# A change to a kernel

A Trainium2 kernel in Tile. Each change is traced through the code before it is run; then its result is given, and at the end why.

## The inputs

From the reference program:

~~~python
D_MODEL = 1024
BATCH = 1
SEQ = 512
DEPTH = 1
D_MIX = D_MODEL
N_HEADS = 8
N_KV_HEADS = 2
HEAD_DIM = 64
D_ATTN = N_HEADS * HEAD_DIM
D_KV = N_KV_HEADS * HEAD_DIM
WINDOW = 128
BLOCK = 128
D_GMLP = D_MIX - D_ATTN
CHUNK = 128
N_GMLP_GROUPS = 8
GMLP_GROUP_DIM = D_GMLP // N_GMLP_GROUPS
D_IN = D_ATTN + 2 * D_KV + 2 * D_GMLP
N_EXPERTS = 16
CAPACITY_FACTOR = 2
D_FF_EXPERT = 2816
EPS = 1e-6
MASK_VALUE = -1e30
kernel_name = "hymba_ec_hybrid_encoder_block"
_drawn_inputs = setup_inputs
def setup_inputs(seed: int = 0) -> dict:
    key = jax.random.key(seed)
    ks = jax.random.split(key, 24)
    nrm = jax.random.normal
    L, D = DEPTH, D_MODEL
    return {
        "x": nrm(ks[0], (BATCH, SEQ, D), jnp.float32),
        "c": nrm(ks[1], (BATCH, D), jnp.float32),
        "w_ada": nrm(ks[2], (L, D, 6 * D), jnp.float32) * (0.5 * D ** -0.5),
        "b_ada": 0.01 * nrm(ks[3], (L, 6 * D), jnp.float32),
        "norm_pre_mix": 1.0 + 0.1 * nrm(ks[4], (L, D), jnp.float32),
        "norm_post_mix": 1.0 + 0.1 * nrm(ks[5], (L, D), jnp.float32),
        "w_in": nrm(ks[6], (L, D, D_IN), jnp.float32) * D ** -0.5,
        "sink": 0.5 * nrm(ks[7], (L, N_HEADS), jnp.float32),
        "sgu_ln_g": 1.0 + 0.1 * nrm(ks[8], (L, D_GMLP), jnp.float32),
        "sgu_ln_b": 0.01 * nrm(ks[9], (L, D_GMLP), jnp.float32),
        "w_s": nrm(ks[10], (L, N_GMLP_GROUPS, CHUNK, CHUNK), jnp.float32) * CHUNK ** -0.5,
        "b_s": 1.0 + 0.1 * nrm(ks[11], (L, N_GMLP_GROUPS, CHUNK), jnp.float32),
        "norm_out_attn": 1.0 + 0.1 * nrm(ks[12], (L, D_ATTN), jnp.float32),
        "norm_out_gmlp": 1.0 + 0.1 * nrm(ks[13], (L, D_GMLP), jnp.float32),
        "w_out": nrm(ks[14], (L, D_MIX, D), jnp.float32) * D_MIX ** -0.5,
        "norm_pre_ffn": 1.0 + 0.1 * nrm(ks[15], (L, D), jnp.float32),
        "norm_post_ffn": 1.0 + 0.1 * nrm(ks[16], (L, D), jnp.float32),
        "w_router": nrm(ks[17], (L, D, N_EXPERTS), jnp.float32) * D ** -0.5,
        "w_gate": nrm(ks[18], (L, N_EXPERTS, D, D_FF_EXPERT), jnp.float32) * D ** -0.5,
        "w_up": nrm(ks[19], (L, N_EXPERTS, D, D_FF_EXPERT), jnp.float32) * D ** -0.5,
        "w_down": nrm(ks[20], (L, N_EXPERTS, D_FF_EXPERT, D), jnp.float32) * D_FF_EXPERT ** -0.5,
    }
def setup_inputs(seed=0):
    import zlib
    import numpy as np
    out = dict(_drawn_inputs(seed))
    spreads = {}
    factors = {'sink': 6.305, 'sgu_ln_b': 17.039}
    for name, (base, spread) in spreads.items():
        noise = np.random.default_rng([zlib.crc32(name.encode()), seed]).standard_normal(out[name].shape)
        drawn = base * np.exp(spread * noise) if base else spread * noise
        out[name] = __import__('jax').numpy.asarray(drawn.astype(out[name].dtype))
    for name, factor in factors.items():
        out[name] = (out[name] * factor).astype(out[name].dtype)
    return out
~~~

## The kernel

This version passes the check below. Parts that the changes do not touch are left out, as marked.

~~~python
from contextlib import ExitStack
import concourse.bass as bass
import concourse.tile as tile
from concourse import mybir
from concourse._compat import with_exitstack
F32 = mybir.dt.float32
F32R = mybir.dt.float32r
BF16 = mybir.dt.bfloat16
I32 = mybir.dt.int32
AF = mybir.ActivationFunctionType
OP = mybir.AluOpType
P = 128
S, D = 512, 1024
NB = S // P
KD = D // P
NH, NKV, HD = 8, 2, 64
DA = NH * HD
DKV = NKV * HD
DG = D - DA
NG = 8
DIN = DA + 2 * DKV + 2 * DG
NE = 16
FF = 2816
# ... lines 24 to 34 stand in the diff
                  sgu_ln_b, w_s, b_s, norm_out_attn, norm_out_gmlp, w_out, norm_pre_ffn,
                  norm_post_ffn, w_router, w_gate, w_up, w_down, out):
    nc = tc.nc
    cp = ctx.enter_context(tc.tile_pool(name="cp", bufs=1))
# ... lines 39 to 46 stand in the diff
        return cp.tile([P] + shape, dt, name=name, tag=f"place{i}")
    def bank(name="b"):
# ... lines 49 to 70 stand in the diff
        for h in range(2):
            t = slot([FF], name="qtr")
            if q == 0:
                a = t[:, :2048].rearrange("p (k s w) -> p k s w", k=8, s=2)
                for k in range(KD):
                    nc.sync.dma_start(a[:, k], ada[:, k, 0:2, h * P:(h + 1) * P])
            else:
                a = t[:, :2048].rearrange("p (k s w) -> p k s w", k=4, s=2)
                for k in range(4):
                    nc.sync.dma_start(a[:, k], ada[:, h * 4 + k, 0:2, q * 256:(q + 1) * 256])
# ... lines 81 to 89 stand in the diff
                          norm_out_attn[0, g * 256:(g + 1) * 256].rearrange("(j d) -> j d", d=HD))
    np1 += 4
    nsink = wk.tile([P, NH], F32, name="nsink")
    nc.sync.dma_start(nsink, sink.to_broadcast([P, NH]))
    wr = cp.tile([P, KD, NE], F32, name="wr")
    nc.sync.dma_start(wr, w_router[0].rearrange("(k p) e -> p k e", p=P))
    sgu = wk.tile([P, 2 * D], F32, name="sgu")
    wsT, lng, lnb = sgu[:, :D].rearrange("p (g t) -> p g t", g=NG), sgu[:, D:D + DG], sgu[:, D + DG:]
    nc.sync.dma_start(lng, sgu_ln_g.to_broadcast([P, DG]))
# ... lines 99 to 126 stand in the diff
        dist, neg = t2k([3 * P]), t2k([3 * P])
        nc.gpsimd.iota(dist, pattern=[[1, 3 * P]], base=-P, channel_multiplier=-1,
                       allow_small_or_imprecise_dtypes=True)
        nc.gpsimd.tensor_scalar(neg, dist, -1.0, 0.0, op0=OP.mult, op1=OP.add)
# ... lines 131 to 137 left out
    def rsqrt(dst, v, n):
        i = rs.tile([P, n], I32, name="rs_i", tag=f"rs_i{n}")
        nc.vector.tensor_scalar(i, v.bitcast(I32), 1, None, op0=OP.logical_shift_right)
        nc.vector.tensor_scalar(i, i, -1.0, float(0x5F3759DF), op0=OP.mult, op1=OP.add)
        h = rs.tile([P, n], F32, name="rs_h", tag=f"rs_h{n}")
        nc.vector.tensor_scalar(h, v, -0.5, None, op0=OP.mult)
        y = i.bitcast(F32)
        t = rs.tile([P, n], F32, name="rs_t", tag=f"rs_t{n}")
        for r in range(3):
            nc.vector.tensor_tensor(t, y, y, op=OP.mult)
            nc.vector.tensor_tensor(t, t, h, op=OP.mult)
            o = dst if r == 2 else rs.tile([P, n], F32, name="rs_y", tag=f"rs_y{n}")
            nc.vector.scalar_tensor_tensor(o, t, 1.5, y, op0=OP.add, op1=OP.mult)
            y = o
    def sumsq(dst, src, junk):
        nc.scalar.activation(junk, src, AF.Square, accum_out=dst)
    def rms(src, n, junk, dst=None):
        parts = src if isinstance(src, list) else [src]
        ss = rs.tile([P, len(parts)], F32, name="ss", tag=f"ss{len(parts)}")
        for i, p in enumerate(parts):
            sumsq(ss[:, i:i + 1], p, junk[:, :p.shape[1]])
        if len(parts) > 1:
            nc.vector.tensor_tensor(ss[:, 0:1], ss[:, 0:1], ss[:, 1:2], op=OP.add)
        v = rs.tile([P, 1], F32, name="vv")
        nc.vector.tensor_scalar(v, ss[:, 0:1], 1.0 / n, EPS, op0=OP.mult, op1=OP.add)
        r = rs.tile([P, 1], F32, name="rr", bufs=4) if dst is None else dst
        rsqrt(r, v, 1)
        return r
    pc = [cp.tile([P, 64], F32, name=f"pc{i}") for i in range(2)]
    def pcol(nm, k, n=1):
        i, r = col[nm]
        return pc[i][:, r + k:r + k + n]
    def param_cols(i, n):
        p = bank("pp")
        nc.tensor.transpose(p[:, :n], prm[:n, i], ident[:n, :n])
        nc.vector.tensor_copy(pc[i][:, :n], p[:, :n])
    param_cols(0, np0)
    cs = cp.tile([P, 8], F32, name="cs")
    nc.scalar.activation(cs, pcol("c", 0, 8), AF.Silu)
    for o in (8, 32):
        nc.vector.tensor_scalar(pcol("ba", o, 8), pcol("ba", o, 8), 1.0, None, op0=OP.add)
    junk = wk.tile([P, D], BF16, name="junk")
# ... lines 180 to 217 stand in the diff
        return pt[:, :n].rearrange("p (q j z) -> p q j z", j=4, z=32)[:, :, :, 0]
    def mod1_cols(q):
# ... lines 220 to 227 stand in the diff
    def mod1_first(k):
        pm = bank("pm")
        for kk in range(0, KD, 2):
            for j in range(4):
# ... lines 232 to 238 stand in the diff
        nc.vector.tensor_tensor(s1[:, k:k + 1], s1[:, k:k + 1], pcol("npm", k), op=OP.mult)
# ... lines 240 to 250 stand in the diff
    def mm3(o, ah, al, bh, bl, start, stop):
        nc.tensor.matmul(o, ah, bh, start=start, stop=False)
        nc.tensor.matmul(o, ah, bl, start=False, stop=False)
        nc.tensor.matmul(o, al, bh, start=False, stop=stop)
    qkp = [bank("qkp") for _ in range(6)]
    def qkv(k):
        w = qtr[k][1]
        wh, wl = wparts()
        vh, vl = wparts()
        split(wh[:, :512].rearrange("p (j g d) -> p g j d", g=2, j=4),
              wl[:, :512].rearrange("p (j g d) -> p g j d", g=2, j=4),
              w[:, :512].rearrange("p (g j d) -> p g j d", g=2, j=4))
        split(vh[:, :256], vl[:, :256], w[:, 512:])
# ... lines 264 to 271 stand in the diff
    modulate(1)
    for q in range(1, 4):
# ... lines 274 to 286 stand in the diff
        nc.scalar.activation(qT[:, m], qkp[m], AF.Copy, scale=-HD ** -0.5)
    v_sb = wk.tile([P, NB, DKV], F32, name="v_sb")
    vT = t2k([S])
    nc.vector.tensor_copy(vT, qkp[5])
    pv = bank("pv")
    for b in range(NB):
        nc.tensor.transpose(pv[:, b * P:(b + 1) * P], vT[:, b * P:(b + 1) * P], ident)
    nc.vector.tensor_copy(v_sb.rearrange("p b d -> p (b d)"), pv)
    vn = place(0, [NB, DG], F32, "vn")
    us = []
    probs, po = {}, {}
    def attn_scores(n, j):
# ... lines 299 to 305 stand in the diff
        for g in range(2):
            h = g * 4 + j
            sp = bank("sp")
            nc.tensor.matmul(sp[:, :w], qT[g * 64:(g + 1) * 64, j, n * P:(n + 1) * P],
                             kT[g * 64:(g + 1) * 64, k0 * P:k1 * P], start=True, stop=True)
            nc.vector.tensor_tensor_reduce(out=pr[:, g, :w], in0=sp[:, :w], in1=bias[:, h, off:off + w],
                                           scale=1.0, scalar=nsink[:, h:h + 1], op0=OP.add, op1=OP.min,
# ... lines 313 to 319 left out
    def attn_out(n, j):
        k0, k1 = max(0, n - 1), min(NB, n + 2)
        w = (k1 - k0) * P
        if j == 0:
            po[n] = bank("po")
        pT = []
        for g in range(2):
            pt = bank("ptr")
            for i in range(k1 - k0):
                nc.tensor.transpose(pt[:, i * P:(i + 1) * P], probs[n, j][:, g, i * P:(i + 1) * P], ident)
            pT.append(t2k([3 * P]))
            if g:
                nc.vector.tensor_copy(pT[g][:, :w], pt[:, :w])
            else:
                nc.scalar.activation(pT[g][:, :w], pt[:, :w], AF.Copy)
        for i in range(k1 - k0):
            for g in range(2):
                nc.tensor.matmul(po[n][g * HD:(g + 1) * HD, j * P:(j + 1) * P], v_sb[:, k0 + i, g * HD:(g + 1) * HD],
                                 pT[g][:, i * P:(i + 1) * P], start=(i == 0), stop=(i == k1 - k0 - 1))
    mix = {}
# ... lines 340 to 344 left out
    va = cp.tile([P, NB], F32, name="va")
    def attn_end(n):
        mh, ml = mix_parts(n, 0)
        nc.scalar.activation(mh, po[n], AF.Copy)
        nc.vector.tensor_tensor(ml, po[n], mh.bitcast(F32), op=OP.subtract)
        sq = t2k([S])
        nc.scalar.activation(sq, po[n], AF.Square)
        p = bank("pva")
# ... lines 353 to 361 stand in the diff
        nc.vector.bn_aggr(mv, st)
        nc.vector.tensor_scalar(mv[:, 1:2], mv[:, 1:2], EPS, None, op0=OP.add)
        r = rs.tile([P, 1], F32, name="rln")
        rsqrt(r, mv[:, 1:2], 1)
        nc.vector.tensor_scalar(v, v, mv[:, 0:1], r, op0=OP.subtract, op1=OP.mult)
        nc.gpsimd.tensor_tensor(v, v, lng, op=OP.mult)
        nc.gpsimd.tensor_tensor(v, v, lnb, op=OP.add)
    def spatial():
        for g in range(0, NG, 2):
            pz = bank("pz")
            for r in range(2):
                nc.tensor.matmul(pz[:, r * 256:(r + 1) * 256], wsT[:, g + r], vn[:, :, (g + r) * 64:(g + r + 1) * 64],
                                 start=True, stop=True)
            for r in range(2):
                u = us[0][:, :, (g + r) * 64:(g + r + 1) * 64]
                nc.vector.scalar_tensor_tensor(u, pz[:, r * 256:(r + 1) * 256].rearrange("p (b c) -> p b c", b=NB),
                                               pcol("bs", g + r), u, op0=OP.add, op1=OP.mult)
    def gmlp(b):
        z = us[0][:, b]
        vg = rs.tile([P, 1], F32, name="vg")
        sumsq(vg, z, junk[:, :DG])
        nc.vector.tensor_scalar(vg, vg, 1.0 / DG, EPS, op0=OP.mult, op1=OP.add)
        nc.vector.tensor_tensor(vg, vg, va[:, b:b + 1], op=OP.mult)
        r = rs.tile([P, 1], F32, name="rr", bufs=4)
        rsqrt(r, vg, 1)
        nc.vector.tensor_scalar(z, z, r, va[:, b:b + 1], op0=OP.mult, op1=OP.mult)
        p = bank("mx")
        for k in range(4):
            nc.tensor.transpose(p[:, k * P:(k + 1) * P], z[:, k * P:(k + 1) * P], ident)
        mh, ml = mix_parts(b, 1)
        nc.scalar.activation(mh, p, AF.Copy)
        nc.vector.tensor_tensor(ml, p, mh.bitcast(F32), op=OP.subtract)
# ... lines 394 to 439 stand in the diff
            for k in range(4):
                kk = i * 4 + k
# ... lines 442 to 498 stand in the diff
                r0 = g * 256 + kk * P
                nc.sync.dma_start(t[g * HD:(g + 1) * HD], w_out[0, r0:r0 + P, :].rearrange("(j d) f -> d j f", d=HD))
        else:
            nc.sync.dma_start(t, rows_of(w_out[0, kk * 256:(kk + 1) * 256, :]))
# ... lines 503 to 527 stand in the diff
            sumsq(ss[:, hf:hf + 1], py[hf], jk[:, cc])
            nc.vector.tensor_tensor(t[:, cc], py[hf], G0[:, cc], op=OP.mult)
        v = rs.tile([P, 1], F32, name="vy")
        nc.vector.tensor_scalar(v, va[:, b:b + 1], EPS * D, ss[:, 0:1], op0=OP.mult, op1=OP.add)
        nc.vector.tensor_scalar(v, v, ss[:, 1:2], 1.0 / D, op0=OP.add, op1=OP.mult)
        r = rs.tile([P, 1], F32, name="rr", bufs=4)
        rsqrt(r, v, 1)
        xb = x_sb[:, b]
        nc.vector.scalar_tensor_tensor(xb, t, r, xb, op0=OP.mult, op1=OP.add)
    def affinity(b):
        xb = x_sb[:, b]
        jk = wk.tile([P, D], BF16, name="jk")
        hT = wk.tile([P, KD, P], F32, name="hT")
        for i in range(2):
            p = bank("ph")
            for k in range(4):
                nc.tensor.transpose(p[:, k * P:(k + 1) * P], xb[:, (i * 4 + k) * P:(i * 4 + k + 1) * P], ident)
            pv = p.rearrange("p (k t) -> p k t", k=4)
            if i:
                nc.vector.tensor_copy(hT[:, 4:8], pv)
            else:
# ... lines 549 to 558 stand in the diff
        sm = rs.tile([P, 1], F32, name="sm")
        nc.scalar.activation(lg, lg, AF.Exp, bias=mx, accum_out=sm)
# ... lines 561 to 588 stand in the diff
        for b in range(NB):
            nc.tensor.transpose(p[:, b * P:(b + 1) * P], afs[:, b, e:e + 1].to_broadcast([P, P]), ident)
        rank = rs.tile([P, NB], F32, name="rank")
        for b in range(NB):
            o = (NB - 1 - b) * P
            nc.vector.scalar_tensor_tensor(scr, p, afs[:, b, e:e + 1], before[:, o:o + S],
                                           op0=OP.subtract, op1=OP.is_gt, accum_out=rank[:, b:b + 1])
        nc.vector.tensor_tensor(oh, iota64.unsqueeze(1).to_broadcast([P, NB, CAP]),
# ... lines 597 to 611 stand in the diff
            nc.tensor.matmul(pgc[:, 0:1], oh2[:, b].rearrange("p a c -> p (a c)"), aff[:, b, e:e + 1],
                             start=(b == 0), stop=(b == NB - 1))
        gc = rs.tile([P, 1], F32, name="gc")
        nc.vector.tensor_copy(gc, pgc[:, 0:1])
        GC[e] = gc
        po = bank("pot")
        for b in range(NB):
            nc.tensor.transpose(po[:, b * P:(b + 1) * P], oh2[:, b].rearrange("p a c -> p (a c)"), ident)
        ot = otb[e % 2]
        nc.scalar.activation(ot, po, AF.Copy)
        OT[e] = ot
    NW = [512, 512, FH - 1024]
    def up_proj(e, w):
        pb = [bank("pf") for _ in range(3)]
        for k in range(KD):
            t = chunk(w[0, e, k * P:(k + 1) * P, :])
            for n in range(3):
                for h in range(2):
                    o = h * FH + n * 512
# ... lines 631 to 640 stand in the diff
            nc.vector.tensor_tensor(hs, pu[n][:, :NW[n]], hs, op=OP.mult)
        hv = hid.rearrange("p (c j) -> p j c", j=NJ)
        for j0 in range(0, NJ, 4):
            n = min(4, NJ - j0)
            p = bank("pht")
# ... lines 646 to 651 stand in the diff
            for q in range(4):
                t = chunk(wd[:, q * FF:(q + 1) * FF])
                o = q * FF
                while o < (q + 1) * FF:
                    j, r = divmod(o, D)
                    dh, c0 = divmod(r, 512)
                    n = min(512 - c0, (q + 1) * FF - o)
                    nc.tensor.matmul(pd[dh * 64:(dh + 1) * 64, c0:c0 + n], hT[:, j, h * CAP:(h + 1) * CAP],
                                     t[:, o - q * FF:o - q * FF + n], start=(h == 0 and j == 0),
                                     stop=(h == 1 and j == NJ - 1))
                    o += n
        nc.vector.tensor_scalar(oe, pd, GC[e], None, op0=OP.mult)
        if e == 0:
            Y.extend(place(i, [2, D], F32, "y") for i in range(2))
        for b in range(NB):
            for dh in range(2):
# ... lines 668 to 692 stand in the diff
_OUTS = [((1, 512, 1024), 'float32')]
def kernel(**inputs):
    import numpy as _np
# ... lines 696 to 701 left out
    for name in _INS:
        a = _np.ascontiguousarray(inputs[name])
        arrays[f"in_{name}_dram"] = a
        args.append(nc.dram_tensor(f"in_{name}_dram", a.shape, _mybir.dt.from_np(a.dtype), kind="ExternalInput").ap())
    for i, (shape, dtype) in enumerate(_OUTS):
        dt = _mybir.dt.from_np(_np.dtype(dtype))
        args.append(nc.dram_tensor(f"out_{i}_dram", shape, dt, kind="ExternalOutput").ap())
# ... lines 709 to 713 left out
~~~

## The check

Each version is built for the chip and then run in the instruction-level simulator with its race detector on. The run must end, and the outputs must be finite and agree with the reference within bounds. A version can fail by a data race, a semaphore race, a deadlock, NaN or inf, wrong values, a read of memory that it has not written, or a refusal by the build. The simulator fills memory that was never written with NaN and refuses most reads of bytes that still belong to an earlier tile. Tile gives a tile its slot at its first write; tiles of one tag take their slots in the order in which the code first writes them, while other ready work may be reordered; a deadlock over slots is found when the kernel is built. The race detector takes semaphore waits and drains, with what follows from them, as order. Queue order serves between TensorE's matmuls and transposes, except in the row-tile case below; on another engine it does not order a compute instruction's write after an earlier compute instruction's read, whatever the distance. It also counts as data races, when nothing orders them, two engines on one PSUM bank and 32-partition quadrant, reads included; two matmuls from different row tiles of one tiling mode into one bank and quadrant; and two Pool instructions in which different Q7 cores both read or both write the same 16 partitions, the cores being counted from each operand's start partition. A wait on an engine's compute instruction covers its earlier compute instructions. Most reads of SBUF or PSUM bytes last written under another tensor's name are refused, padding included.

## Change 1, to the kernel above

~~~diff
--- before.py
+++ after.py
@@ -24,11 +24,10 @@
 FH = FF // 2
 CAP = 2 * S // NE
 EPS = 1e-6
-N1, N2 = 6, 7
+N1, N2, N3 = 6, 2, 4
 _SET = dict(dynamic_dma_scratch_size=1024)
 NJ = FH // P
-ORDER = ("A0 g0 g1 A1 g2 m0 g3 m1 B0 g4 m2 g5 m3 A2 g6 m4 g7 m5 V0 V1 V2 V3 B1 u0 m6 u1 m7 A3 u2 n0 u3 n1 "
-         "B2 u4 n2 u5 n3 u6 u7 U0 U1 U2 U3 S B3 Z0 Z1 Z2 Z3")
+LAG = 4
 TINY = 2.0 ** -126
 @with_exitstack
 def encoder_block(ctx, tc, x, c, w_ada, b_ada, norm_pre_mix, norm_post_mix, w_in, sink, sgu_ln_g,
@@ -39,8 +38,11 @@
     rs = ctx.enter_context(tc.tile_pool(name="rs", bufs=2))
     sl = ctx.enter_context(tc.tile_pool(name="sl", bufs=N1))
     ps = ctx.enter_context(tc.tile_pool(name="ps", bufs=8, space=bass.MemoryType.PSUM))
-    pre = ExitStack()
-    wk = pre.enter_context(tc.tile_pool(name="wk", bufs=1))
+    def phase(name, side, bufs=1):
+        st = ExitStack()
+        return st, st.enter_context(tc.tile_pool(name=name, bufs=bufs, side=side, reuse_waits="tile"))
+    closeL, left = phase("left", "left")
+    closeR, wk = phase("right", "right")
     def slot(shape, name="s"):
         return sl.tile([P] + shape, F32, name=name, tag="slot")
     def place(i, shape, dt, name):
@@ -49,22 +51,21 @@
         return ps.tile([P, 512], F32, name=name, tag="bank")
     def rows_of(ap):
         return ap.rearrange("(k p) f -> p k f", p=P)
+    def by_row(v):
+        return v.rearrange("(k p) -> k p", p=P)
+    prm = wk.tile([P, 2, P], F32, name="prm")
+    col = {}
+    def params(i, lst):
+        row = 0
+        for nm, ap, n in lst:
+            nc.sync.dma_start(prm[row:row + n, i], ap)
+            col[nm] = (i, row)
+            row += n
+        return row
+    np0 = params(0, (("c", by_row(c[0]), 8), ("ba", by_row(b_ada[0]), 48), ("npm", by_row(norm_pre_mix[0]), 8)))
     x_sb = cp.tile([P, NB, D], F32, name="x_sb")
     for b in range(NB):
         nc.sync.dma_start(x_sb[:, b, :], x[0, b * P:(b + 1) * P, :])
-    prm = wk.tile([P, 2, P], F32, name="prm")
-    col = {}
-    def params(i, queue, lst):
-        row = 0
-        for nm, ap, n in lst:
-            queue.dma_start(prm[row:row + n, i], ap)
-            col[nm] = (i, row)
-            row += n
-        return row
-    def by_row(v):
-        return v.rearrange("(k p) -> k p", p=P)
-    np0 = params(0, nc.scalar, (("c", by_row(c[0]), 8), ("ba", by_row(b_ada[0]), 48),
-                                ("npm", by_row(norm_pre_mix[0]), 8)))
     ada = w_ada[0].rearrange("(k p) (m f) -> p k m f", p=P, m=6)
     qtr = []
     for q in range(4):
@@ -81,9 +82,8 @@
             kk = 2 * q + h
             nc.sync.dma_start(t[:, 2048:], w_in[0, kk * P:(kk + 1) * P, 0:768])
             qtr.append((a, t[:, 2048:]))
-    np1 = params(1, nc.sync, (("npf", by_row(norm_pre_ffn[0]), 8), ("pom", by_row(norm_post_mix[0]), 8),
-                              ("pof", by_row(norm_post_ffn[0]), 8), ("nog", by_row(norm_out_gmlp[0]), 4),
-                              ("bs", b_s[0], 8)))
+    np1 = params(1, (("npf", by_row(norm_pre_ffn[0]), 8), ("pom", by_row(norm_post_mix[0]), 8),
+                     ("pof", by_row(norm_post_ffn[0]), 8), ("nog", by_row(norm_out_gmlp[0]), 4), ("bs", b_s[0], 8)))
     col["noa"] = (1, np1)
     for g in range(2):
         nc.sync.dma_start(prm[np1:np1 + 4, 1, g * HD:(g + 1) * HD],
@@ -99,28 +99,31 @@
     nc.sync.dma_start(lnb, sgu_ln_b.to_broadcast([P, DG]))
     wst = slot([NG, P], name="wst")
     nc.sync.dma_start(wst, w_s[0].rearrange("g t s -> t g s"))
-    def load_win(lo):
-        ts = []
-        for i in range(2):
-            t = slot([4, 512], name="wi")
-            nc.sync.dma_start(t, rows_of(w_in[0, i * 512:(i + 1) * 512, lo:lo + 512]))
-            ts.append(t)
-        return ts
+    w_gu = {}
+    def load_gu(s, i):
+        lo = 1280 if s == "g" else 768
+        t = slot([4, 512], name="wi")
+        nc.sync.dma_start(t, rows_of(w_in[0, i * 512:(i + 1) * 512, lo:lo + 512]))
+        w_gu[s, i] = t
+    load_gu("g", 0)
+    load_gu("g", 1)
     ident = cp.tile([P, P], F32, name="ident")
     nc.gpsimd.memset(ident, 0.0)
     nc.gpsimd.affine_select(out=ident, in_=ident, compare_op=OP.not_equal, fill=1.0, base=0,
                             pattern=[[-1, P]], channel_multiplier=1)
+    ones = cp.tile([P, 1], F32, name="ones")
+    nc.gpsimd.memset(ones, 1.0)
     iota64 = cp.tile([P, CAP], F32, name="iota64")
     nc.gpsimd.iota(iota64, pattern=[[1, CAP]], base=0, channel_multiplier=0,
                    allow_small_or_imprecise_dtypes=True)
-    ones = cp.tile([P, 1], F32, name="ones")
-    nc.gpsimd.memset(ones, 1.0)
     before = cp.tile([P, 3 * P + S], BF16, name="before")
     nc.gpsimd.memset(before, 0.0)
     nc.gpsimd.affine_select(out=before, in_=before, compare_op=OP.is_ge, fill=-TINY, base=-3 * P,
                             pattern=[[1, 3 * P + S]], channel_multiplier=-1)
-    nt2 = 4
-    bias = wk.tile([P, NH, 3 * P], BF16, name="bias")
+    bias = left.tile([P, NH, 3 * P], BF16, name="bias")
+    wsp = cp.tile([P, KD, 32], F32, name="wsp")
+    nc.gpsimd.memset(wsp, 0.0)
+    fold = cp.tile([P, NE], F32, name="fold")
     def t2k(shape, dt=F32, name="t2"):
         return wk.tile([P] + shape, dt, name=name, tag="t2", bufs=4)
     def make_bias():
@@ -180,38 +183,33 @@
     ssx = cp.tile([P, NB], F32, name="ssx")
     rx = cp.tile([P, NB], F32, name="rx")
     xT = [place(i, [4, S], F32, "xT") for i in range(2)]
-    for b in range(NB):
-        sumsq(ssx[:, b:b + 1], x_sb[:, b], junk)
-        if b % 2:
-            bb = slice(b - 1, b + 1)
-            nc.vector.tensor_scalar(ssx[:, bb], ssx[:, bb], 1.0 / D, EPS, op0=OP.mult, op1=OP.add)
-            rsqrt(rx[:, bb], ssx[:, bb], 2)
-    def x_cols():
-        for b in range(NB):
-            for i in range(2):
-                xr = t2k([S])
-                nc.vector.tensor_scalar(xr, x_sb[:, b, i * S:(i + 1) * S], rx[:, b:b + 1], None, op0=OP.mult)
-                p = bank()
-                for k in range(4):
-                    nc.tensor.transpose(p[:, k * P:(k + 1) * P], xr[:, k * P:(k + 1) * P], ident)
-                o, v = xT[i][:, :, b * P:(b + 1) * P], p.rearrange("p (k t) -> p k t", k=4)
-                if i:
-                    nc.vector.tensor_copy(o, v)
-                else:
-                    nc.scalar.activation(o, v, AF.Copy)
+    rxb = wk.tile([P, S], F32, name="rxb")
+    def x_cols(b):
+        for i in range(2):
+            p = bank()
+            for k in range(4):
+                kk = i * 4 + k
+                nc.tensor.transpose(p[:, k * P:(k + 1) * P], x_sb[:, b, kk * P:(kk + 1) * P], ident)
+            o, v = xT[i][:, :, b * P:(b + 1) * P], p.rearrange("p (k t) -> p k t", k=4)
+            nc.vector.tensor_copy(o, v)
+    def x_norm():
+        nc.vector.tensor_scalar(ssx, ssx, 1.0 / D, EPS, op0=OP.mult, op1=OP.add)
+        rsqrt(rx, ssx, NB)
+        p = bank("rxp")
+        for b in range(NB):
+            nc.tensor.transpose(p[:, b * P:(b + 1) * P], rx[:, b:b + 1].to_broadcast([P, P]), ident)
+        nc.scalar.activation(rxb, p, AF.Copy)
     s1 = cp.tile([P, 8], F32, name="s1")
     sh1 = cp.tile([P, 8], F32, name="sh1")
     hhp = [place(2 + i, [4, S], F32R, "hh") for i in range(2)]
     hlp = [place(4 + i, [4, S], F32R, "hl") for i in range(2)]
     hh = [hhp[k // 4][:, k % 4] for k in range(KD)]
     hl = [hlp[k // 4][:, k % 4] for k in range(KD)]
-    def mod_rows(pm, k, w, n):
+    def mod_rows(pm, k, w, n, first, last):
         for j in range(4):
             nc.tensor.matmul(pm[32 * j:32 * j + 32, :n], cs[:, k:k + 1].to_broadcast([P, 32]), w[:, j],
-                             start=(k == 0), stop=(k == KD - 1), tile_position=(0, 32 * j))
-    def mod_cols(pm, n):
-        rows = wk.tile([P, 512], F32, name="t2", tag="t2", bufs=nt2)
-        nc.vector.tensor_copy(rows[:, :n], pm[:, :n])
+                             start=first, stop=last, tile_position=(0, 32 * j))
+    def mod_cols(rows, n):
         pt = bank("pt")
         for q in range(n // P):
             nc.tensor.transpose(pt[:, q * P:(q + 1) * P], rows[:, q * P:(q + 1) * P], ident)
@@ -220,8 +218,11 @@
         ks = slice(2 * q, 2 * q + 2)
         pm = bank("pm")
         for k in range(KD):
-            mod_rows(pm, k, qtr[2 * q + k // 4][0][:, k % 4].rearrange("p s (q w) -> p (s q) w", q=2), P)
-        m = mod_cols(pm, P)[:, 0]
+            mod_rows(pm, k, qtr[2 * q + k // 4][0][:, k % 4].rearrange("p s (q w) -> p (s q) w", q=2), P,
+                     k == 0, k == KD - 1)
+        rows = rs.tile([P, P], F32, name="rows")
+        nc.vector.tensor_copy(rows, pm[:, :P])
+        m = mod_cols(rows, P)[:, 0]
         nc.vector.tensor_tensor(s1[:, ks], m[:, 2:4], pcol("ba", 8 + 2 * q, 2), op=OP.add)
         nc.vector.tensor_tensor(s1[:, ks], s1[:, ks], pcol("npm", 2 * q, 2), op=OP.mult)
         nc.vector.tensor_tensor(sh1[:, ks], m[:, 0:2], pcol("ba", 2 * q, 2), op=OP.add)
@@ -232,7 +233,9 @@
                 nc.tensor.matmul(pm[32 * j:32 * j + 32, :P], cs[:, kk + j % 2:kk + j % 2 + 1].to_broadcast([P, 32]),
                                  qtr[k][0][:, kk + j % 2, j // 2], start=(kk == 0), stop=(kk == KD - 2),
                                  tile_position=(0, 32 * j))
-        m = mod_cols(pm, P)[:, 0]
+        rows = rs.tile([P, P], F32, name="rows")
+        nc.vector.tensor_copy(rows, pm[:, :P])
+        m = mod_cols(rows, P)[:, 0]
         ms = rs.tile([P, 2], F32, name="ms")
         nc.vector.reduce_sum(ms, m.rearrange("p (s r) -> p s r", s=2), axis=mybir.AxisListType.X)
         nc.vector.tensor_tensor(s1[:, k:k + 1], ms[:, 1:2], pcol("ba", 8 + k), op=OP.add)
@@ -240,11 +243,11 @@
         nc.vector.tensor_tensor(sh1[:, k:k + 1], ms[:, 0:1], pcol("ba", k), op=OP.add)
     def modulate(k):
         hf = t2k([S])
-        nc.scalar.activation(hf, xT[k // 4][:, k % 4], AF.Identity, scale=s1[:, k:k + 1], bias=sh1[:, k:k + 1])
-        nc.vector.tensor_copy(hh[k], hf)
-        nc.vector.tensor_tensor(hl[k], hf, hh[k].bitcast(F32), op=OP.subtract)
+        nc.vector.scalar_tensor_tensor(hf, xT[k // 4][:, k % 4], s1[:, k:k + 1], rxb, op0=OP.mult, op1=OP.mult)
+        nc.scalar.activation(hh[k], hf, AF.Identity, bias=sh1[:, k:k + 1])
+        nc.vector.scalar_tensor_tensor(hl[k], hf, sh1[:, k:k + 1], hh[k].bitcast(F32), op0=OP.add, op1=OP.subtract)
     def wparts():
-        return (wk.tile([P, 640], F32R, name="wh", bufs=3), wk.tile([P, 640], F32R, name="wl", bufs=3))
+        return (left.tile([P, 640], F32R, name="wh", bufs=3), left.tile([P, 640], F32R, name="wl", bufs=3))
     def split(hi, lo, src):
         nc.scalar.activation(hi, src, AF.Copy)
         nc.gpsimd.tensor_tensor(lo, src, hi.bitcast(F32), op=OP.subtract)
@@ -264,8 +267,11 @@
         for m in range(6):
             h, l, c0 = (wh, wl, m * P) if m < 4 else (vh, vl, (m - 4) * P)
             mm3(qkp[m], h[:, c0:c0 + P], l[:, c0:c0 + P], hh[k], hl[k], k == 0, k == KD - 1)
+    for b in range(NB):
+        sumsq(ssx[:, b:b + 1], x_sb[:, b], junk)
+        x_cols(b)
+    x_norm()
     mod1_first(0)
-    x_cols()
     modulate(0)
     mod1_first(1)
     qkv(0)
@@ -274,13 +280,16 @@
         qkv(2 * q - 1)
         mod1_cols(q)
         modulate(2 * q)
+        modulate(2 * q + 1)
         qkv(2 * q)
-        modulate(2 * q + 1)
     qkv(KD - 1)
     make_bias()
     param_cols(1, np1)
     nc.vector.tensor_scalar(nsink, nsink, -1.0, None, op0=OP.mult)
-    qk = wk.tile([P, 5, S], F32, name="qk")
+    nc.vector.tensor_tensor(fold, ident[:, 0:16], ident[:, 32:48], op=OP.add)
+    for j in (2, 3):
+        nc.vector.tensor_tensor(fold, fold, ident[:, 32 * j:32 * j + 16], op=OP.add)
+    qk = left.tile([P, 5, S], F32, name="qk")
     qT, kT = qk[:, 0:4], qk[:, 4]
     nc.vector.tensor_copy(kT, qkp[4])
     for m in range(4):
@@ -299,7 +308,7 @@
         k0, k1 = max(0, n - 1), min(NB, n + 2)
         w = (k1 - k0) * P
         off = (k0 - n + 1) * P
-        pr = wk.tile([P, 2, 3 * P + 1], F32, name="pr", bufs=5)
+        pr = wk.tile([P, 2, 3 * P + 1], F32, name="pr", bufs=LAG + 2)
         nc.gpsimd.tensor_copy(pr[:, :, w], nsink.rearrange("p (g j) -> p j g", j=4)[:, j])
         m = rs.tile([P, 2], F32, name="am", bufs=3)
         dn = rs.tile([P, 2], F32, name="dn", bufs=3)
@@ -353,9 +362,8 @@
         for j in range(4):
             nc.tensor.matmul(p[:, 0:1], sq[:, j * P:(j + 1) * P], ones, start=(j == 0), stop=(j == 3))
         nc.vector.tensor_scalar(va[:, n:n + 1], p[:, 0:1], 1.0 / DA, EPS, op0=OP.mult, op1=OP.add)
-    def gate_v(b, p):
+    def gate_norm(b):
         v = vn[:, b]
-        nc.scalar.activation(v, p, AF.Gelu_apprx_tanh)
         st = rs.tile([P, 6], F32, name="st")
         nc.vector.bn_stats(st, v)
         mv = rs.tile([P, 2], F32, name="mv")
@@ -394,46 +402,39 @@
     G0 = cp.tile([P, D], F32, name="G0")
     mods = cp.tile([P, 4, 8], F32, name="mods")
     g1c, sh2, s2, g2c = (mods[:, i] for i in range(4))
-    acc = {}
-    def mod2a(k):
-        if k == 0:
-            acc[0] = bank("pm2")
-        t = slot([4, 512], name="ada2")
-        nc.sync.dma_start(t, w_ada[0, k * P:(k + 1) * P, 2048:4096].rearrange("p (j w) -> p j w", j=4))
-        mod_rows(acc[0], k, t, 512)
-        if k == KD - 1:
-            m = mod_cols(acc[0], 512)
-            for i, o in ((0, 16), (1, 24)):
-                nc.vector.tensor_tensor(mods[:, i].rearrange("p (j q) -> p q j", j=2), m[:, :, 2 * i:2 * i + 2],
-                                        pcol("ba", o, 8).rearrange("p (j q) -> p q j", j=2), op=OP.add)
+    racc = cp.tile([P, 256], F32, name="racc")
+    rb = cp.tile([P, NE], F32, name="rb")
+    def mod2(i, kk):
+        t = slot([2, 4, 256], name="ada2")
+        nc.sync.dma_start(t.rearrange("p k j w -> p k (j w)"), ada[:, 2 * kk:2 * kk + 2, 2 + i])
+        pm = bank("pm2")
+        for r in range(2):
+            mod_rows(pm, kk * 2 + r, t[:, r], 256, r == 0, r == 1)
+        if kk == 0:
+            nc.vector.tensor_copy(racc, pm[:, :256])
+        else:
+            nc.vector.tensor_tensor(racc, pm[:, :256], racc, op=OP.add)
+        if kk < 3:
+            return
+        m = mod_cols(racc, 256)
+        nc.vector.tensor_tensor(mods[:, i].rearrange("p (j q) -> p q j", j=4), m,
+                                pcol("ba", 16 + 8 * i, 8).rearrange("p (j q) -> p q j", j=4), op=OP.add)
+        if i == 0:
             nc.vector.tensor_tensor(g1c, g1c, pcol("pom", 0, 8), op=OP.mult)
             spread(G0, g1c)
-    def mod2b(i, kk):
-        if kk == 0:
-            acc[i] = bank("pm3")
-        t = slot([2, 4, 256], name="ada3")
-        for r in range(2):
-            k = kk * 2 + r
-            nc.sync.dma_start(t[:, r], w_ada[0, k * P:(k + 1) * P, 2048 + i * 1024:3072 + i * 1024]
-                              .rearrange("p (j w) -> p j w", j=4))
-        for r in range(2):
-            mod_rows(acc[i], kk * 2 + r, t[:, r], 256)
-        if kk == 3:
-            m = mod_cols(acc[i], 256)
-            nc.vector.tensor_tensor(mods[:, i].rearrange("p (j q) -> p q j", j=4), m,
-                                    pcol("ba", 16 + 8 * i, 8).rearrange("p (j q) -> p q j", j=4), op=OP.add)
-            if i == 3:
-                nc.vector.tensor_tensor(g2c, g2c, pcol("pof", 0, 8), op=OP.mult)
-                return
+        elif i == 2:
             nc.vector.tensor_tensor(s2, s2, pcol("npf", 0, 8), op=OP.mult)
             pb = bank("pb")
             for k in range(KD):
-                nc.tensor.matmul(pb[:, :NE], sh2[:, k:k + 1].to_broadcast([P, P]), wr[:, k],
-                                 start=(k == 0), stop=(k == KD - 1))
+                mod_rows_c(pb, sh2[:, k:k + 1], wr[:, k], k == 0, k == KD - 1)
             nc.vector.tensor_copy(rb, pb[:, :NE])
-            nc.vector.tensor_tensor(ws, wr, s2.unsqueeze(2).to_broadcast([P, KD, NE]), op=OP.mult)
-    rb = cp.tile([P, NE], F32, name="rb")
-    ws = cp.tile([P, KD, NE], F32, name="ws")
+            nc.vector.tensor_tensor(wsp[:, :, :NE], wr, s2.unsqueeze(2).to_broadcast([P, KD, NE]), op=OP.mult)
+        elif i == 3:
+            nc.vector.tensor_tensor(g2c, g2c, pcol("pof", 0, 8), op=OP.mult)
+    def mod_rows_c(pm, colv, w, first, last):
+        for j in range(4):
+            nc.tensor.matmul(pm[32 * j:32 * j + 32, :NE], colv.to_broadcast([P, 32]), w, start=first, stop=last,
+                             tile_position=(0, 32 * j))
     def spread(dst, cols):
         for i in range(2):
             p = bank("spr")
@@ -442,57 +443,43 @@
                 nc.tensor.matmul(p[:, k * P:(k + 1) * P], cols[:, kk:kk + 1].to_broadcast([P, P]), ident,
                                  start=True, stop=True)
             nc.scalar.activation(dst[:, i * 512:(i + 1) * 512], p, AF.Copy)
-    wu_wg = {"g": load_win(1280), "u": load_win(768)}
     pacc = {}
     def unit(s, k):
         if k == 0:
             pacc[s] = [bank("p" + s) for _ in range(NB)]
         wh, wl = (w[:, :512] for w in wparts())
-        split(wh, wl, wu_wg[s][k // 4][:, k % 4])
+        split(wh, wl, w_gu[s, k // 4][:, k % 4])
         for b in range(NB):
             t = slice(b * P, (b + 1) * P)
             mm3(pacc[s][b], hh[k][:, t], hl[k][:, t], wh, wl, k == 0, k == KD - 1)
-    def A(n):
-        for j in range(4):
-            attn_scores(n, j)
-    def B(n):
-        for j in range(4):
-            attn_out(n, j)
-        attn_end(n)
+    def gelu(s, dst):
+        for b in range(NB):
+            nc.scalar.activation(dst[:, b], pacc[s][b], AF.Gelu_apprx_tanh)
     for i in range(2):
         p = bank()
         for g in range(4):
             nc.tensor.transpose(p[:, g * P:(g + 1) * P], wst[:, i * 4 + g], ident)
         nc.scalar.activation(wsT[:, i * 4:(i + 1) * 4], p.rearrange("p (g t) -> p g t", g=4), AF.Copy)
-    def step(s):
-        if s[0] in "gu":
-            unit(s[0], int(s[1]))
-        elif s[0] == "m":
-            mod2a(int(s[1]))
-        elif s[0] == "n":
-            mod2b(2, int(s[1]))
-        elif s[0] == "A":
-            A(int(s[1]))
-        elif s[0] == "B":
-            B(int(s[1]))
-        elif s[0] == "V":
-            gate_v(int(s[1]), pacc["g"][int(s[1])])
-        elif s[0] == "U":
-            if not us:
-                us.append(place(4, [NB, DG], F32, "us"))
-            nc.scalar.activation(us[0][:, int(s[1])], pacc["u"][int(s[1])], AF.Gelu_apprx_tanh)
-        elif s[0] == "S":
-            spatial()
-        elif s[0] == "Z":
-            gmlp(int(s[1]))
-    for s in ORDER.split():
-        step(s)
-    pre.close()
-    pre = ExitStack()
-    wk = pre.enter_context(tc.tile_pool(name="wk2", bufs=1))
-    nt2 = 1
+    def B(i):
+        attn_out(i // 4, i % 4)
+        if i % 4 == 3:
+            attn_end(i // 4)
+    for i in range(16):
+        attn_scores(i // 4, i % 4)
+        if i >= LAG:
+            B(i - LAG)
+        if i in (4, 6):
+            load_gu("u", (i - 4) // 2)
+        if i < 12:
+            mod2(i // 4, i % 4)
+        unit("gu"[i // 8], i % 8)
+        if i == 7:
+            gelu("g", vn)
+        if 8 <= i < 12:
+            gate_norm(i - 8)
+    closeL.close()
     wo = []
-    for kk in range(4):
+    def out_weights(kk, pool):
         t = slot([2, D], name="wo")
         if kk < 2:
             for g in range(2):
@@ -503,25 +490,33 @@
         for r in range(2):
             k = kk * 2 + r
             g = pcol("noa", k) if k < 4 else pcol("nog", k - 4)
-            hi = wk.tile([P, D], F32R, name="woh", bufs=8)
-            lo = wk.tile([P, D], F32R, name="wol", bufs=8)
+            hi = pool.tile([P, D], F32R, name="woh", bufs=4)
+            lo = pool.tile([P, D], F32R, name="wol", bufs=4)
             nc.scalar.activation(hi, t[:, r], AF.Copy, scale=g)
-            nc.vector.scalar_tensor_tensor(lo, t[:, r], g, hi.bitcast(F32), op0=OP.mult, op1=OP.subtract)
+            if r == 0:
+                nc.gpsimd.tensor_scalar(t[:, r], t[:, r], g, 0.0, op0=OP.mult, op1=OP.add)
+                nc.gpsimd.tensor_tensor(lo, t[:, r], hi.bitcast(F32), op=OP.subtract)
+            else:
+                nc.vector.scalar_tensor_tensor(lo, t[:, r], g, hi.bitcast(F32), op0=OP.mult, op1=OP.subtract)
             wo.append((hi, lo))
     aff = cp.tile([P, NB, NE], F32, name="aff")
     afs = cp.tile([P, NB, NE], F32, name="afs")
     r2 = cp.tile([P, NB], F32, name="r2")
-    def project(b):
-        py = [bank("py") for _ in range(2)]
+    pyb = {}
+    def project(b, k0, k1):
+        if k0 == 0:
+            pyb[b] = [bank("py") for _ in range(2)]
+        for hf in range(2):
+            cc = slice(hf * 512, (hf + 1) * 512)
+            for k in range(k0, k1):
+                wh, wl = wo[k]
+                t = slice(k % 4 * P, (k % 4 + 1) * P)
+                mm3(pyb[b][hf], mix[b, k // 4][:, 0, t], mix[b, k // 4][:, 1, t], wh[:, cc], wl[:, cc],
+                    k == 0, k == KD - 1)
+    def residual(b):
+        py = pyb[b]
         jk = wk.tile([P, D], BF16, name="jk")
         ss = rs.tile([P, 2], F32, name="ss")
-        for hf in range(2):
-            cc = slice(hf * 512, (hf + 1) * 512)
-            for k in range(KD):
-                wh, wl = wo[k]
-                t = slice(k % 4 * P, (k % 4 + 1) * P)
-                mm3(py[hf], mix[b, k // 4][:, 0, t], mix[b, k // 4][:, 1, t], wh[:, cc], wl[:, cc],
-                    k == 0, k == KD - 1)
         t = wk.tile([P, D], F32, name="t", bufs=2)
         for hf in range(2):
             cc = slice(hf * 512, (hf + 1) * 512)
@@ -549,10 +544,16 @@
                 nc.scalar.activation(hT[:, 0:4], pv, AF.Copy)
         rms(xb, D, jk, r2[:, b:b + 1])
         pl = bank("pl")
-        for k in range(KD):
-            nc.tensor.matmul(pl[:, :NE], hT[:, k], ws[:, k], start=(k == 0), stop=(k == KD - 1))
+        for r in range(2):
+            for j in range(4):
+                nc.tensor.matmul(pl[32 * j:32 * j + 32, :P], wsp[:, 4 * r + j], hT[:, 4 * r + j], start=(r == 0),
+                                 stop=(r == 1), tile_position=(0, 32 * j))
+        lt = rs.tile([P, P], F32, name="rows")
+        nc.vector.tensor_copy(lt, pl[:, :P])
+        pl2 = bank("pl2")
+        nc.tensor.matmul(pl2[:, :NE], lt, fold, start=True, stop=True)
         lg = rs.tile([P, NE], F32, name="lg")
-        nc.vector.scalar_tensor_tensor(lg, pl[:, :NE], r2[:, b:b + 1], rb, op0=OP.mult, op1=OP.add)
+        nc.vector.scalar_tensor_tensor(lg, pl2[:, :NE], r2[:, b:b + 1], rb, op0=OP.mult, op1=OP.add)
         mx = rs.tile([P, 1], F32, name="mx")
         nc.vector.reduce_max(mx, lg, axis=mybir.AxisListType.X)
         nc.vector.tensor_scalar(mx, mx, -1.0, None, op0=OP.mult)
@@ -561,28 +562,58 @@
         nc.vector.reciprocal(sm, sm)
         nc.vector.tensor_scalar(aff[:, b], lg, sm, None, op0=OP.mult)
         nc.vector.tensor_scalar(afs[:, b], aff[:, b], 2.0 ** 24, None, op0=OP.mult)
+    closeL, left = phase("outL", "left")
+    us.append(place(4, [NB, DG], F32, "us"))
+    gelu("u", us[0])
+    B(16 - LAG)
+    out_weights(0, left)
+    out_weights(1, left)
+    for i in range(17 - LAG, 16):
+        B(i)
+    spatial()
+    for b in range(2):
+        project(b, 0, 4)
     for b in range(NB):
-        project(b)
-        if b:
-            affinity(b - 1)
-        mod2b(3, b)
-    affinity(NB - 1)
-    pre.close()
-    s2p = ctx.enter_context(tc.tile_pool(name="s2p", bufs=N2))
+        gmlp(b)
+    closeR.close()
+    closeR, wk = phase("outR", "right")
+    out_weights(2, wk)
+    out_weights(3, wk)
+    project(0, 4, KD)
+    residual(0)
+    mod2(3, 0)
+    project(1, 4, KD)
+    affinity(0)
+    residual(1)
+    mod2(3, 1)
+    project(2, 0, KD)
+    mod2(3, 2)
+    affinity(1)
+    residual(2)
+    mod2(3, 3)
+    project(3, 0, KD)
+    affinity(2)
+    residual(3)
+    affinity(3)
+    closeL.close()
+    closeR.close()
+    s2p = ctx.enter_context(tc.tile_pool(name="s2p", bufs=N2, side="left", reuse_waits="tile"))
+    s3p = ctx.enter_context(tc.tile_pool(name="s3p", bufs=N3, side="right", reuse_waits="tile"))
     nch = [0]
-    def chunk(ap):
-        i = nch[0] % (N1 + N2)
+    def chunk(ap, shape=(FF,)):
+        i = nch[0] % (N1 + N2 + N3)
         nch[0] += 1
-        t = (sl if i < N1 else s2p).tile([P, FF], F32, name="w", tag="slot")
+        t = (sl if i < N1 else s2p if i < N1 + N2 else s3p).tile([P] + list(shape), F32, name="w", tag="slot")
         nc.sync.dma_start(t, ap)
         return t
     t0, t1, t2, t3 = (place(i, [2048], F32, "ex") for i in (4, 5, 2, 3))
     hid, scr = t0[:, :FH], t0[:, 1536:2048]
     hT, oe = t1[:, :FH].rearrange("p (j t) -> p j t", j=NJ), t1[:, 1536:2048]
-    xsb = [t2[:, i * S:(i + 1) * S].rearrange("p (k c) -> p k c", k=KD) for i in range(2)]
+    xsb = [t2[:, i * S:(i + 1) * S] for i in range(2)]
     otb = [t2[:, (2 + i) * S:(3 + i) * S] for i in range(2)]
     oh, ohr = (t3[:, i * 256:(i + 1) * 256].rearrange("p (b c) -> p b c", b=NB) for i in range(2))
     oh2 = t3[:, S:2 * S].rearrange("p (b a c) -> p b a c", b=NB, a=2)
+    G1 = t3[:, D:]
     XS, GC, OT, Y = {}, {}, {}, []
     def route(e):
         p = bank("rt")
@@ -597,15 +628,20 @@
                                 rank.unsqueeze(2).to_broadcast([P, NB, CAP]), op=OP.is_equal)
         nc.vector.tensor_tensor(ohr, oh, r2.unsqueeze(2).to_broadcast([P, NB, CAP]), op=OP.mult)
         px = bank("px")
-        for k in range(KD):
-            for b in range(NB):
-                nc.tensor.matmul(px[:, k * CAP:(k + 1) * CAP], x_sb[:, b, k * P:(k + 1) * P], ohr[:, b],
+        for b in range(NB):
+            for h in range(2):
+                nc.tensor.matmul(px[h * CAP:(h + 1) * CAP, :], ohr[:, b], x_sb[:, b, h * S:(h + 1) * S],
                                  start=(b == 0), stop=(b == NB - 1))
-        xs = xsb[e % 2]
-        nc.vector.tensor_tensor(xs, px.rearrange("p (k c) -> p k c", k=KD),
-                                s2.unsqueeze(2).to_broadcast([P, KD, CAP]), op=OP.mult)
-        nc.vector.tensor_tensor(xs, xs, sh2.unsqueeze(2).to_broadcast([P, KD, CAP]), op=OP.add)
-        XS[e] = xs
+        nc.scalar.activation(scr, px, AF.Copy)
+        pt = bank("pxt")
+        for q in range(4):
+            nc.tensor.transpose(pt[:, q * P:(q + 1) * P], scr[:, q * P:(q + 1) * P], ident)
+        xs = xsb[e % 2].rearrange("p (h q c) -> p h q c", h=2, q=4)
+        def chan(v):
+            return v.rearrange("p (h q) -> p h q", h=2).unsqueeze(3).to_broadcast([P, 2, 4, CAP])
+        nc.vector.tensor_tensor(xs, pt.rearrange("p (q h c) -> p h q c", q=4, h=2), chan(s2), op=OP.mult)
+        nc.vector.tensor_tensor(xs, xs, chan(sh2), op=OP.add)
+        XS[e] = xsb[e % 2].rearrange("p (k c) -> p k c", k=KD)
         nc.gpsimd.tensor_copy(oh2, oh.unsqueeze(2).to_broadcast([P, NB, 2, CAP]))
         pgc = bank("pgc")
         for b in range(NB):
@@ -631,10 +667,11 @@
                     nc.tensor.matmul(pb[n][h * 64:(h + 1) * 64, :NW[n]], XS[e][:, k], t[:, o:o + NW[n]],
                                      start=(k == 0), stop=(k == KD - 1))
         return pb
-    def expert(e):
+    def hidden(e, between):
         pg = up_proj(e, w_gate)
         for n in range(3):
             nc.scalar.activation(hid[:, n * 512:n * 512 + NW[n]], pg[n][:, :NW[n]], AF.Silu)
+        between()
         pu = up_proj(e, w_up)
         for n in range(3):
             hs = hid[:, n * 512:n * 512 + NW[n]]
@@ -646,6 +683,10 @@
             for j in range(n):
                 nc.tensor.transpose(p[:, j * P:(j + 1) * P], hv[:, j0 + j], ident)
             nc.scalar.activation(hT[:, j0:j0 + n], p.rearrange("p (j t) -> p j t", j=4)[:, :n], AF.Copy)
+    def y_part(b, h):
+        return Y[b // 2][:, b % 2, h * 512:(h + 1) * 512]
+    def expert(e, between):
+        hidden(e, between)
         pd = bank("pd")
         for h in range(2):
             wd = w_down[0, e, h * FH:(h + 1) * FH, :].rearrange("(p j) d -> p (j d)", j=NJ)
@@ -668,25 +709,54 @@
                 p = bank("pys")
                 nc.tensor.matmul(p, OT[e][dh * 64:(dh + 1) * 64, b * P:(b + 1) * P], oe[dh * 64:(dh + 1) * 64, :],
                                  start=True, stop=True)
-                yb = Y[b // 2][:, b % 2, dh * 512:(dh + 1) * 512]
+                yb = y_part(b, dh)
                 if e == 0:
                     nc.vector.tensor_copy(yb, p)
                 else:
                     nc.vector.tensor_tensor(yb, p, yb, op=OP.add)
+    def last_expert(e):
+        hidden(e, lambda: None)
+        fin = [(s2p if i else s3p).tile([P, 2, D], F32, name="fin", tag="slot") for i in range(2)]
+        ssf = rs.tile([P, 2, NB], F32, name="ssf")
+        for dh in range(2):
+            ds = slice(dh * 512, (dh + 1) * 512)
+            pd = bank("pd")
+            for h in range(2):
+                wd = w_down[0, e, h * FH:(h + 1) * FH, ds].rearrange("(p j) d -> p j d", j=NJ)
+                for j0 in range(0, NJ, 4):
+                    j1 = min(j0 + 4, NJ)
+                    t = chunk(wd[:, j0:j1], [j1 - j0, 512])
+                    for j in range(j0, j1):
+                        for q in range(2):
+                            nc.tensor.matmul(pd[q * 64:(q + 1) * 64, :256], hT[:, j, h * CAP:(h + 1) * CAP],
+                                             t[:, j - j0, q * 256:(q + 1) * 256], start=(h == 0 and j == 0),
+                                             stop=(h == 1 and j == NJ - 1))
+            nc.vector.tensor_scalar(oe[:, :256], pd[:, :256], GC[e], None, op0=OP.mult)
+            for b in range(NB):
+                p = bank("pys")
+                for q in range(2):
+                    nc.tensor.matmul(p[:, q * 256:(q + 1) * 256], OT[e][q * 64:(q + 1) * 64, b * P:(b + 1) * P],
+                                     oe[q * 64:(q + 1) * 64, :256], start=True, stop=True)
+                yb = y_part(b, dh)
+                nc.vector.tensor_tensor(yb, p, yb, op=OP.add)
+                sumsq(ssf[:, dh, b:b + 1], yb, scr)
+                nc.gpsimd.tensor_tensor(fin[b // 2][:, b % 2, ds], yb, G1[:, ds], op=OP.mult)
+        for i in range(2):
+            v = rs.tile([P, 2], F32, name="vf")
+            nc.vector.tensor_tensor(v, ssf[:, 0, 2 * i:2 * i + 2], ssf[:, 1, 2 * i:2 * i + 2], op=OP.add)
+            nc.vector.tensor_scalar(v, v, 1.0 / D, EPS, op0=OP.mult, op1=OP.add)
+            r = rs.tile([P, 2], F32, name="rf")
+            rsqrt(r, v, 2)
+            for b in (2 * i, 2 * i + 1):
+                f = fin[i][:, b % 2]
+                nc.vector.scalar_tensor_tensor(f, f, r[:, b % 2:b % 2 + 1], x_sb[:, b], op0=OP.mult, op1=OP.add)
+                nc.sync.dma_start(out[0, b * P:(b + 1) * P, :], f)
     route(0)
-    for e in range(NE):
-        if e + 1 < NE:
-            route(e + 1)
-        expert(e)
-    G1 = s2p.tile([P, D], F32, name="G1", tag="slot")
-    spread(G1, g2c)
-    for b in range(NB):
-        t = s2p.tile([P, D], F32, name="fin", tag="slot")
-        y = Y[b // 2][:, b % 2]
-        r = rms(y, D, t)
-        nc.vector.scalar_tensor_tensor(t, y, r, G1, op0=OP.mult, op1=OP.mult)
-        nc.vector.tensor_tensor(t, t, x_sb[:, b], op=OP.add)
-        nc.sync.dma_start(out[0, b * P:(b + 1) * P, :], t)
+    for e in range(NE - 1):
+        expert(e, lambda: route(e + 1))
+        if e == 0:
+            spread(G1, g2c)
+    last_expert(NE - 1)
 _INS = ['x', 'c', 'w_ada', 'b_ada', 'norm_pre_mix', 'norm_post_mix', 'w_in', 'sink', 'sgu_ln_g', 'sgu_ln_b',
         'w_s', 'b_s', 'norm_out_attn', 'norm_out_gmlp', 'w_out', 'norm_pre_ffn', 'norm_post_ffn', 'w_router',
         'w_gate', 'w_up', 'w_down']
~~~

### Trace

1. The diff in order.
 - Constants: `N3`, `LAG`; `ORDER` goes.
 - Pools: sided `left`/`right` phases; `bias`, `wh`, `wl`, `qk` move to `left`.
 - Loads: `prm` set 0 moves to the sync queue ahead of `x_sb`; `load_gu` loads the gate weights early.
 - New `cp` tiles: `wsp`, `fold`, `racc`.
 - x path: `x_cols(b)` transposes raw x, `x_norm` builds `rxb`, `modulate` applies it.
 - `mod_rows` takes flags, `mod_cols` takes SBUF rows, `mod2` replaces `mod2a`/`mod2b`.
 - Attention, gate and modulation interleave in a 16-trip loop.
 - Output: `out_weights` with a pool, `project` in halves, `residual` split off.
 - Affinity: logits by column tiles, then `fold`.
 - Weight chunks: three pools of 6, 2 and 4 slots.
 - `route`: `px` turned round, copied to `scr`, transposed into `pxt`, then scaled.
 - Last expert: own down projection with fused final norm; `G1` in `t3`.

2. Does the raw-x path give the same h? `p[:, b*P+t]` is the transpose of `rx[:, b:b + 1].to_broadcast([P, P])`, that is rx[t, b] on every partition, copied to `rxb`. `modulate` forms xT·s1·rxb, `hh` adds `sh1` in the activation, and `hl` is (hf + sh1) − hh. All of `ssx` is written by the four `sumsq` calls before `x_norm`. The arithmetic holds.

3. Slots in `sl`, 6 of them. The writes come in the order 8 `qtr`, `wst`, g0, g1, then `ada2` tiles with u0 at trip 4 and u1 at trip 6. qtr0 dies after `qkv(0)`, whose inputs (c, b_ada, x) stand earlier on the sync queue, so the seventh write is served. At trip 6 the holders are g1, u0, u1 and `ada2` tiles that die in their own trip. No cycle.

4. `mod2(0, 0)`: `t` is [P, 2, 4, 256], viewed as [P, 2, 1024], against `ada[:, 0:2, 2]`, also [P, 2, 1024]. `mod_rows` writes four quadrants with r == 0 as start and r == 1 as stop. `racc` is copied at kk 0 and added to for kk 1 to 3. `mod_cols(racc, 256)` gives [P, 2, 4], and `mods[:, i]` viewed as p q j is [P, 2, 4]. Offsets 16, 24, 32 and 40 match g1, sh2, s2, g2. This is sound.

5. PSUM in the loop, 8 banks. Trips 0 to 7 hold four gate banks and, from trip 4, one `po`, leaving at least three for `sp`, `ptr`, `pm2`, `pt` and the other short-lived banks. `gelu("g", vn)` at trip 7 frees four before `unit("u", 0)` at trip 8 takes four. Step 12 − 4 of the lagged output keeps one `po` at a time. The banks suffice.

6. Phase closings. `closeL` follows trip 15, after the last `attn_scores` and `unit`, so `bias`, `qk`, `wh`, `wl` have no later reader. `closeR` follows `gmlp`, after the last use of `v_sb`, `sgu`, `junk` and `pr`. `mix` storage is in lines left out. It is read after the old `pre.close()` too, which only shows that it outlived that pool. `us` takes place 4 after `hl` 0 to 3 end at trip 11. No stale read is visible.

7. Affinity. `pl[32*j:32*j + 32, :P]` accumulates `wsp[:, 4r + j]` against `hT`. The 16 padded columns are zeroed by the memset. `fold[p, e]` is 1 where p = 32j + e, so `pl2` sums the four quadrants. `wsp[:, :, :NE]` is written in `mod2(2, 3)` at trip 11, before use. Values agree.

8. `route(0)`. `px[h*64:(h+1)*64, :]` takes stationary `ohr[:, b]` [128, 64] and moving 512 columns, each half starting its own quadrants at b = 0. `scr` holds rows (h, c) and columns q·128 + p. After the transposes, `pt[p, q*128 + h*64 + c]` is channel h·512 + q·128 + p of token c.
 Which views meet next? `xs` is `rearrange("p (h q c) -> p h q c", h=2, q=4)`, shape [128, 2, 4, 64]. `chan(s2)` is [128, 2, 4, 64]. The input is `pt.rearrange("p (q h c) -> p q h c", q=4, h=2)`, shape [128, 4, 2, 64]. The dims are never permuted to h q. An elementwise op is thus given an output and second input of 2×4×64 and a first input of 4×2×64. The sizes agree only in total.

9. What if only the total counted? Block k of `xs` would take block k of `pt`. Block 1 should be h 0, q 1 (channels 128 to 255), but `pt` block 1 is q 0, h 1 (channels 512 to 639). Middle block 4 (h 1, q 0) would take q 2, h 0. Only blocks 0 and 7 would match, so every expert would see permuted channels. So the line is wrong on either reading. The other elementwise calls printed match shapes dim by dim, for example `v_sb.rearrange("p b d -> p (b d)")` against `pv`, and `p.rearrange("p (k t) -> p k t", k=4)` against `hT[:, 0:4]`. The Trainium skill does not say whether the builder compares shapes.

10. `last_expert`, the scatter. For q = 0 and 1, `nc.tensor.matmul(p[:, q * 256:(q + 1) * 256], OT[e][q * 64:(q + 1) * 64, ...], oe[q * 64:(q + 1) * 64, :256]` uses 64 contraction rows starting at partition 0, then 64. Both write all 128 partitions of one bank `p`. The row tile follows from the operands' start partition, so these are two row tiles of one mode. In `expert` each dh has its own `bank("pys")`. Here does anything order the two? There is no data dependency, since the columns are disjoint, and TensorE queue order is not enough across row tiles. The Trainium skill's PSUM page says different row tiles may not access one bank at once and that software must keep them apart. This is a certain race if the run gets that far.

11. Remaining places. `GC` in `rs` with 2 buffers holds e and e + 1. `xsb` alternates by e. `fin` takes one slot each of `s3p` and `s2p`, leaving three and one for chunks, so loads progress. `G1` is filled after expert 0 and shares `t3` with `oh` in disjoint columns.

12. Weighing. Two faults stand. The mismatched views in `route` are met while the program is being built, at the first `route(0)`; the `pys` bank shared by two row tiles is met only in a run. A shape comparison in the builder would stop at [128, 2, 4, 64] against [128, 4, 2, 64]. If it counts only elements, the row-tile race is reported, with wrong values behind it. The forecast is a refusal at build, with the data race as the next likeliest.

Verdict before the run: the build refuses it (chance of passing: 3 in 100).

### Result

The version failed with a data race.

~~~text
PsumBankConflict: PSUM bank conflict (core 0): PE WRITE(pys_7315) and the earlier PE WRITE(pys_7315) both use PSUM bank 5, partitions 0-31, and nothing orders them: the earlier instruction is PE instruction #4176 and engine PE is only synchronized with PE instructions through #4175. PSUM collision: two Tensor Engine matmuls from different row tiles (stationary operands at SBUF partitions 0 and 64, tiling mode 64x128) write the same PSUM bank quadrant (partitions 0-127 and 0-127) without ordering. The PE array runs different row tiles of one tiling mode concurrently; on trn2 this is NRT error 1004 (PSUM_COLLISION) at 4 or more fp32 columns per matmul and silently wrong sums at 1-2 columns.
Prior Instruction I-7316 :  PE Matmult wait:S[DVE_49]>=788 out=[dt.float32@pys_7315_set:[[512, 128], [1, 256]]] in=[dt.float32@ex_2687_set+1536:[[2048, 64], [1, 256]], dt.float32@ex_2688_set+1536:[[2048, 64], [1, 128]]] start_tensor_calc=True stop_tensor_calc=True tile_size=(64, 128) tile_position=(0, 0) 
Current Instruction I-7317 :  PE Matmult out=[dt.float32@pys_7315_set+256:[[512, 128], [1, 256]]] in=[dt.float32@ex_2687_set+132608:[[2048, 64], [1, 256]], dt.float32@ex_2688_set+132608:[[2048, 64], [1, 128]]] start_tensor_calc=True stop_tensor_calc=True tile_size=(64, 128) tile_position=(64, 0)  update:S[PE_49]+=2
~~~

## Trying a fix

Step 10 found this fault: I-7316 and I-7317 write columns 0-255 and 256-511 of pys_7315 from row tiles (0, 0) and (64, 0), with PE ordered only through #4175. A repair has to give each q its own bank, as `expert` does for each dh.

~~~diff
--- before.py
+++ after.py
@@ -734,10 +734,11 @@
             nc.vector.tensor_scalar(oe[:, :256], pd[:, :256], GC[e], None, op0=OP.mult)
             for b in range(NB):
-                p = bank("pys")
+                yb = y_part(b, dh)
                 for q in range(2):
-                    nc.tensor.matmul(p[:, q * 256:(q + 1) * 256], OT[e][q * 64:(q + 1) * 64, b * P:(b + 1) * P],
+                    p = bank("pys")
+                    nc.tensor.matmul(p[:, :256], OT[e][q * 64:(q + 1) * 64, b * P:(b + 1) * P],
                                      oe[q * 64:(q + 1) * 64, :256], start=True, stop=True)
-                yb = y_part(b, dh)
-                nc.vector.tensor_tensor(yb, p, yb, op=OP.add)
+                    yq = yb[:, q * 256:(q + 1) * 256]
+                    nc.vector.tensor_tensor(yq, p[:, :256], yq, op=OP.add)
                 sumsq(ssf[:, dh, b:b + 1], yb, scr)
                 nc.gpsimd.tensor_tensor(fin[b // 2][:, b % 2, ds], yb, G1[:, ds], op=OP.mult)
~~~

Each 64-row matmul now has its own bank, as in `expert`, and a reused bank waits for the add that read it. The two adds cover all 512 columns of `yb` before `sumsq` reads them. One `pd` and the short-lived `pys` banks fit in eight. The remaining risk is a value fault that the race hid, in the order of channels in `route` or in the final norm. Chance of passing: 88 in 100.

The patched version passed the check.

The pass confirms that the two row tiles of each block no longer meet in one bank, and that the channel order in `route` and the final norm, which the forecast left open, agree with the reference; the patched version was not run on a chip. The patch cures the fault and adds no wait between the two tiles. It gives up the single 512-column add: each `b` takes two banks and two 256-column adds. A bank for each `q` is not the only possible repair, as the try has it: the message asks for ordering, so a wait of the second matmul on the first would also serve.

## Why change 1 failed

The rule that decides the case is in the Trainium skill's PSUM page: different row tiles may not use one bank and quadrant at once, and software has to keep them apart. Disjoint columns do not help.

A chip would be harmed: page and message give error 1004 at 4 or more fp32 columns, and these matmuls write 256. Before the change, the only scatter was the one in `expert`, protected by `bank("pys")` inside its `dh` loop, one bank per row tile.

The trace in hindsight. Step 10 reached the fault, with the right operands and rule, and called it certain. Steps 8, 9 and 12 spoiled the forecast. They held that the scaled copy from `pt` into `xs` pairs a 4×2 view with a 2×4 one and so is wrong "on either reading", and ranked a build refusal first. The failing version was built and ran as far as the last expert's scatter, so nothing refused that statement. The patched version leaves it unchanged and agrees with the reference, so the channels are not permuted either.

Step 8 misquoted the line: `pt.rearrange("p (q h c) -> p h q c", q=4, h=2)` permutes the dims to h q and has the shape [128, 2, 4, 64] of `xs` and `chan(s2)`, not [128, 4, 2, 64]. Reading the view's target dims in the diff once more, before building on them, was the missing check. Step 9 itself left open whether the builder compares shapes. The forecast of a refusal rested on unknown builder behaviour as well, and should have ranked below the race, which rests on a rule that a page states.

To carry over. When matmuls take their operands from different row tiles of one tiling mode, check that their outputs lie in different PSUM banks or quadrants or that a wait or an explicit drain orders them; neither queue order nor disjoint columns in one bank and quadrant separate them. Rank a fault that a stated rule makes certain above one that needs unknown builder behaviour.
